# A change to a kernel

A Trainium2 kernel in raw Bass. Each change is traced through the code before it is run; then its result is given, and at the end why.

## The inputs

From the reference program:

~~~python
D_MODEL = 1024
BATCH = 1
SEQ = 256
DEPTH = 2
MEM_LEN = 256
CONV_CH = D_MODEL // 4
CONV_WIDTH = 31
CONV_PAD = (CONV_WIDTH - 1) // 2
DIFF_HEADS = 4
DIFF_W = D_MODEL // 2
DIFF_DV = DIFF_W // DIFF_HEADS
DIFF_DH = DIFF_DV // 2
DIFF_QK_W = DIFF_HEADS * 2 * DIFF_DH
MEM_HEADS = 4
MEM_W = D_MODEL // 4
MEM_DH = MEM_W // MEM_HEADS
MIX_W = CONV_CH + DIFF_W + MEM_W
IN_W = 2 * CONV_CH + 2 * DIFF_QK_W + DIFF_W + MEM_W
D_FF = 4 * D_MODEL
N_BUCKETS = 32
MAX_DISTANCE = 128
Q_BLOCK = 128
ALPHA = (2.0 * DEPTH) ** 0.25
BETA = (8.0 * DEPTH) ** -0.25
LN_EPS = 1e-5
DEPTH_2 = 1
CHUNK = 64
EPS = 1e-6
ATTN_HEADS = 16
HEAD_DIM = 64
Q_RANK = 256
KV_RANK = 128
IDX_HEADS = 16
IDX_DIM = 64
TOPK_MAX = 256
NUM_BUCKETS = 32
D_INNER = 2 * D_MODEL
SSD_HEADDIM = 64
SSD_HEADS = D_INNER // SSD_HEADDIM
SSD_GROUPS = 8
D_STATE = 128
CONV_W = 4
CONV_DIM = D_INNER + 2 * SSD_GROUPS * D_STATE
D_FF_2 = -(-8 * D_MODEL // (3 * 256)) * 256
IN_COLS = int(sum(IN_SIZES))
def setup_inputs(seed=0):
    out = dict(first_inputs(seed))
    for name, value in second_inputs(seed + 1).items():
        if name != "x":
            out[name + "_2"] = value
    return out
def setup_inputs(seed=0):
    import zlib
    import numpy as np
    out = dict(_drawn_inputs(seed))
    spreads = {}
    factors = {'conv_b': 7.12,
     'conv_ln_g': 8.0,
     'conv_ln_b': 8.0,
     'lambda_q1': 3.715,
     'lambda_k1': 3.048,
     'lambda_q2': 4.105,
     'lambda_k2': 4.213,
     'diff_norm_g': 8.0,
     'post_norm_mix_2': 3.797,
     'pre_norm_ffn_2': 2.833,
     'post_norm_ffn_2': 4.113,
     'q_norm_2': 5.859,
     'kv_norm_2': 8.0,
     'rel_bias_2': 4.253,
     'kidx_norm_2': 6.589,
     'conv_b_2': 8.0,
     'd_skip_2': 3.568,
     'ssd_norm_2': 4.002}
    for name, (base, spread) in spreads.items():
        noise = np.random.default_rng([zlib.crc32(name.encode()), seed]).standard_normal(out[name].shape)
        drawn = base * np.exp(spread * noise) if base else spread * noise
        out[name] = __import__('jax').numpy.asarray(drawn.astype(out[name].dtype))
    for name, factor in factors.items():
        out[name] = (out[name] * factor).astype(out[name].dtype)
    return out
~~~

## The kernel

This version passes the check below. Parts that the changes do not touch are left out, as marked.

~~~python
from contextlib import ExitStack
import numpy as np
import concourse.bass as bass
from concourse import mybir
ALU = mybir.AluOpType
ACT = mybir.ActivationFunctionType
F32 = mybir.dt.float32
I32 = mybir.dt.int32
X = mybir.AxisListType.X
P = 128
T = 256
TT = T // P
D = 1024
DC = D // P
DEPTH = 2
FF = 4 * D
FC = FF // P
TAPS = 31
PAD = TAPS // 2
ALPHA = (2.0 * DEPTH) ** 0.25
LN_EPS = 1e-5
RMS_EPS = 1e-6
RING = 3
ACCS = 4
UCOLS = 512
UROWS = 8
LAYER_UNITS = 30
ADA_AFTER = range(1, 7)
ADA_FIRST = 10
LAYER_ACCS = 44
ACT_STEPS = 4
DVE_STEPS = 150
STEPS = 12
DIFF_STEPS = 8
HEAD_ACCS = 16
LAYER_ROWS = {"b_in": (0, 18), "conv_b": (18, 2), "conv_ln_g": (20, 2), "conv_ln_b": (22, 2), "b_out": (24, 8),
              "ln1_g": (32, 8), "ln1_b": (40, 8), "ln2_g": (48, 8), "ln2_b": (56, 8), "diff_norm_g": (64, 1),
              "conv_w": (65, 62)}
SHARED_ROWS = {"emb_ln_g": (0, 8), "emb_ln_b": (8, 8), "ada_b_2": (16, 48), "pre_norm_mix_2": (64, 8),
               "post_norm_mix_2": (72, 8), "pre_norm_ffn_2": (80, 8), "post_norm_ffn_2": (88, 8),
               "q_norm_2": (96, 2), "kv_norm_2": (98, 1), "ssd_norm_2": (99, 16), "c_2": (115, 8)}
def layer_units():
    units = [("w_mem_kv", 0, 8, 0, 512)]
    units += [("w_in", 0, 8, c, min(UCOLS, 2304 - c)) for c in range(0, 2304, UCOLS)]
    units += [("w_out", 0, 8, c, UCOLS) for c in range(0, D, UCOLS)]
    for j in range(FF // UCOLS):
        units += [("w_up", 0, 8, j * UCOLS, UCOLS)]
        if j in ADA_AFTER:
            units += [("ada_w_2", 0, 8, (j - ADA_AFTER[0]) * UCOLS, UCOLS)]
    units += [("w_down", k, 8, c, UCOLS) for c in range(0, D, UCOLS) for k in range(0, FC, UROWS)]
    assert len(units) == LAYER_UNITS
    return units
TAPS2 = 4
HEADS2 = 16
SSD_HEADS = 32
SSD_GROUPS = 8
INNER = 2 * D
FF2 = 2816
FC2 = FF2 // P
TOPK = 64
STEPS2 = 16
KEPT = 384
FLOOR = -3.0e38
OUT = -1.0e30
COL_Z, COL_XBC, COL_DT, COL_GA, COL_GB = 464, 2512, 6608, 6640, 7664
def block_units():
    def cols(name, first, n, kn=8):
        return [[(name, 0, kn, c, UCOLS, 0)] for c in range(first, first + n, UCOLS)]
# ... lines 69 to 78 left out
BLOCK_UNITS = block_units()
def arrived(n):
    before = 16 * DEPTH * LAYER_UNITS // RING
    return before + 16 * sum(len(BLOCK_UNITS[m]) for m in range(n % RING, n + 1, RING))
class Steps:
    def __init__(self, engine, semaphore, per_layer):
        self.engine, self.semaphore, self.per_layer = engine, semaphore, per_layer
        self.layer, self.n = 0, 0
    def start(self, layer):
        self.layer, self.n = layer, 0
    def begin_layers(self, layer):
        self.before, self.layer, self.n = self.n, layer, self.n
    def end_layers(self):
        assert self.n - self.before == self.per_layer, (self.n - self.before, "linked steps of a layer")
        self.layer, self.n = DEPTH, self.before
    def mark(self, ins):
        self.n += 1
        ins.then_inc(self.semaphore, 1)
    def sync(self, back=0):
        self.engine.wait_ge(self.semaphore, self.layer * self.per_layer + self.n - back)
    def link(self, ins):
        self.mark(ins)
        self.sync()
def build(nc, a, out, stop=None):
    with ExitStack() as ctx:
        def sb(name, shape, dt=F32):
            return ctx.enter_context(nc.sbuf_tensor(name, shape, dt))
        def sem(name):
            return ctx.enter_context(nc.semaphore(name))
# ... lines 108 to 118 left out
        ysq = sb("ysq", [P, DC, T])
# ... lines 120 to 192 left out
        prow = small[:, 0:3, :].rearrange("p a (b c) -> p (a b) c", c=P)
# ... lines 194 to 204 left out
        strips = nc.dram_tensor("strips", (4 * P * 2 * T + T,), F32).ap()
        acc = [ctx.enter_context(nc.psum_tensor(f"acc{i}", [P, 2, T], F32)) for i in range(ACCS)]
        scr = [ctx.enter_context(nc.psum_tensor(f"scr{i}", [P, 2, T], F32)) for i in range(2)]
        ptb = ctx.enter_context(nc.psum_tensor("ptb", [P, 4, P], F32))
        pvb = ctx.enter_context(nc.psum_tensor("pvb", [P, 2, P], F32))
        consts_in, x_in, mem_in, small_in, bias_out, bias_in = map(sem, (
            "consts_in", "x_in", "mem_in", "small_in", "bias_out", "bias_in"))
# ... lines 212 to 220 left out
        x_ready = sem("x_ready")
# ... lines 222 to 232 left out
        y_ready, sq_ready, st_ready, var_ready, rstd_ready, yn_ready = map(sem, (
            "y_ready", "sq_ready", "st_ready", "var_ready", "rstd_ready", "yn_ready"))
        out_ready, stored = sem("out_ready"), sem("stored")
        pos_in, consts2_in, adm_ready = sem("pos_in"), sem("consts2_in"), sem("adm_ready")
        xsq_ready, h2_ready, lat_sq, lat_rstd, lat_ready = map(sem, ("xsq_ready", "h2_ready", "lat_sq", "lat_rstd", "lat_ready"))
# ... lines 238 to 244 left out
            "gate_used", "ys_ready", "zy_ready", "zsq_ready", "gy_ready", "mix2_ready"))
        xres_ready, hf_ready, fin_ready, msq_ready = map(sem, ("xres_ready", "hf_ready", "fin_ready", "msq_ready"))
        units = layer_units()
        block = ctx.enter_context(nc.Block())
        def rows_of(name, dram):
            return dram.rearrange("(r p) -> r p", p=P)
        SMALL_DMAS = 2 * len(LAYER_ROWS) + len(SHARED_ROWS) + 4
        def layer_rows(queue, l):
            for name, (r, n) in LAYER_ROWS.items():
                src = a[name][l]
                if name == "conv_w":
                    src = src.rearrange("t (c p) -> (t c) p", p=P)
                else:
                    src = src.rearrange("(r p) -> r p", p=P)
                queue.dma_start(prow[r:r + n, l, :], src).then_inc(small_in, 16)
        @block.sync
        def _(sp):
            sp.sem_inc(used, RING)
            sp.dma_start(xtok, a["x"][0].rearrange("(t p) d -> p t d", p=P)).then_inc(x_in, 16)
            sp.dma_start(mtok, a["mem"][0].rearrange("(t p) d -> p t d", p=P)).then_inc(mem_in, 16)
            sp.dma_start(ident[:, :], a["k_ident"]).then_inc(consts_in, 16)
            sp.dma_start(ones[:, :, :], a["k_ones"]).then_inc(consts_in, 16)
            sp.dma_start(oneh, a["k_onehot"]).then_inc(consts_in, 16)
            sp.dma_start(tab1[:, :], a["rel_bias"]).then_inc(consts_in, 16)
            sp.dma_start(lam[:, :, 2:4], a["k_lam"]).then_inc(lam_in, 16)
            for i, name in enumerate(("lambda_q1", "lambda_k1", "lambda_q2", "lambda_k2")):
                sp.dma_start(lqk[:, i, :], a[name].rearrange("(o l) d -> o (l d)", o=1).broadcast_to([P, DEPTH * 64]))\
                    .then_inc(lam_in, 16)
            layer_rows(sp, 1)
            for name, (r, n) in SHARED_ROWS.items():
                src = a[name].rearrange("b (r p) -> (b r) p", p=P) if name == "c_2" else a[name].rearrange("(r p) -> r p", p=P)
                sp.dma_start(prow[r:r + n, 2, :], src).then_inc(small_in, 16)
            sp.dma_start(prow[:, 3, :], a["conv_w_2"].rearrange("t (c p) -> (t c) p", p=P)).then_inc(small_in, 16)
            sp.dma_start(prow[0:32, 4, :], a["conv_b_2"].rearrange("(c p) -> c p", p=P)).then_inc(small_in, 16)
            for j in range(2):
                sp.dma_start(prow[32:33, 4, 64 * j:64 * j + 64], a["kidx_norm_2"].rearrange("(o d) -> o d", o=1))\
                    .then_inc(small_in, 16)
            with sp.Fori(0, DEPTH) as l:
                for n, (name, k0, kn, c0, cn) in enumerate(units):
                    s = n % RING
                    sp.wait_ge(used, l * LAYER_UNITS + n + 1)
                    whole = a[name].rearrange("k (l n) -> l k n", l=DEPTH) if name == "ada_w_2" else a[name]
                    src = whole[bass.ds(l, 1), k0 * P:(k0 + kn) * P, c0:c0 + cn]
                    sp.dma_start(ring[:, s, 0:kn, 0:cn], src.rearrange("o (k p) n -> p (o k) n", p=P))\
                        .then_inc(loaded[s], 16)
            for n, parts in enumerate(BLOCK_UNITS):
                s = n % RING
                sp.wait_ge(used, DEPTH * LAYER_UNITS + n + 1)
                flat = ring[:, s].rearrange("p k n -> p (k n)")
                for name, k0, kn, c0, cn, at_col in parts:
                    if name == "w_uv_2":
                        sp.dma_start(flat[:, 0:1024].rearrange("p (h d) -> p h d", d=64),
                                     a[name].rearrange("h c d -> c h d")).then_inc(loaded[s], 16)
                        continue
                    src = a[name][k0 * P:(k0 + kn) * P, c0:c0 + cn].rearrange("(k p) n -> p k n", p=P)
                    dst = ring[:, s, 0:kn, at_col:at_col + cn] if cn <= UCOLS else flat[:, 0:kn * cn].rearrange("p (k n) -> p k n", n=cn)
                    sp.dma_start(dst, src).then_inc(loaded[s], 16)
            for t in range(TT):
                sp.wait_ge(out_ready, 2 * t + 2)
                sp.dma_start(out[0, t * P:(t + 1) * P, :], otok[:, t, :]).then_inc(stored, 16)
            sp.wait_ge(stored, 16 * TT)
        @block.gpsimd
        def _(pool):
            for dst, name in ((tri, "k_tri"), (lo, "k_lo"), (diff, "k_diff"), (tab2, "rel_bias_2")):
                pool.dma_start(dst[:, :], a[name]).then_inc(consts2_in, 16)
            pool.dma_start(groups[:, :, :], a["k_groups"]).then_inc(consts2_in, 16)
            for i, name in enumerate(("dt_bias_2", "a_log_2", "d_skip_2")):
                pool.dma_start(per_head[:, i, :], a[name].rearrange("(o h) -> o h", o=1).broadcast_to([P, SSD_HEADS]))\
                    .then_inc(consts2_in, 16)
            positions = a["positions_2"]
            for g in range(4):
                pool.dma_start(posk[32 * g:32 * g + 32, :], positions[:, 64 * g:64 * g + 64].broadcast_to([32, 64])).then_inc(pos_in, 16)
            pool.dma_start(posq, positions.broadcast_to([P, T])).then_inc(pos_in, 16)
            for t in range(TT):
                pool.dma_start(post[:, t:t + 1], positions[:, t * P:(t + 1) * P].rearrange("o p -> p o")).then_inc(pos_in, 16)
            pool.wait_ge(drained, ACCS + 8)
            pool.dma_start(strips[0:4 * P * 2 * T].rearrange("(h p j) -> p h j", p=P, h=4), offs).then_inc(bias_out, 16)
            pool.wait_ge(bias_out, 16)
            for h in range(4):
                for t in range(TT):
                    first = h * P * 2 * T + T - 1 - t * P
                    src = strips[first:first + P * (2 * T - 1)].rearrange("(p j) -> p j", p=P)[:, 0:T]
                    pool.dma_start(bias1[:, h * TT + t, :], src).then_inc(bias_in, 16)
        @block.scalar
        def _(act):
            steps = Steps(act, act_seq, ACT_STEPS)
            act.sem_inc(drained, ACCS)
            act.sem_inc(pt_ready, 1)
            act.sem_inc(o_drained, 1)
            layer_rows(act, 0)
            bank = [0]
            def full():
                act.wait_ge(filled, steps.layer * LAYER_ACCS + bank[0] + 1)
                bank[0] += 1
                return acc[(bank[0] - 1) % ACCS]
            act.preload_act_table_set("natural_log_exp_and_others")
            for j in range(4):
                b = full()
# ... lines 343 to 359 left out
            for j in range(4):
                b = full()
                for i in range(2):
                    c = 2 * j + i
                    ins = act.activation(x[:, c, :], b[:, i, :], ACT.Identity, scale=pcol[:, 2, c:c + 1],
                                         bias=pcol[:, 2, 8 + c:9 + c])
                    ins.then_inc(drained if i else x_ready, 1)
            def exponentials(i):
                act.wait_ge(nm_ready, l * STEPS + i + 1)
                for j in range(2):
                    ins = act.activation(pr[:, i % 2, j, :], lg[:, i % 2, j, :], ACT.Exp, bias=nm[:, i % 2, j:j + 1],
                                         accum_out=zz[:, i % 2, j:j + 1])
                ins.then_inc(exp_done, 1)
            def weights_back(i, n):
                act.wait_ge(t_full, l * STEPS + i + 1)
                act.activation(pt[:, i % 2, 0:n, :], ptb[:, 0:n, :], ACT.Copy).then_inc(pt_ready, 1)
            def output_back(i):
                act.wait_ge(o_full, l * STEPS + i + 1)
                h, t = i // 2, i % 2
                dst = mixed[:, 2 + h, t * P:(t + 1) * P]
                if i < DIFF_STEPS:
                    ins = act.activation(dst, pvb[:, 0, :], ACT.Identity, bias=lcol[:, 2 + h:3 + h])
                else:
                    ins = act.activation(dst, pvb[:, 0, :], ACT.Copy)
                ins.then_inc(o_drained, 1)
                if i < DIFF_STEPS and t == 1:
                    act.wait_ge(o_drained, l * STEPS + i + 2)
                    act.activation(osq, mixed[:, 2 + h, :], ACT.Square).then_inc(osq_ready, 1)
            def slot(k):
                if k < STEPS:
                    exponentials(k)
                if 0 <= k - 1 < STEPS:
                    weights_back(k - 1, 2 if k - 1 < DIFF_STEPS else 4)
                if 0 <= k - 2 < STEPS:
                    output_back(k - 2)
            def norm_out(g0, b0, count):
                for c in range(DC):
                    act.wait_ge(yn_ready, count + c // 2 + 1)
                    act.activation(x[:, c, :], y[:, c, :], ACT.Identity, scale=pc[:, g0 + c:g0 + c + 1],
                                   bias=pc[:, b0 + c:b0 + c + 1]).then_inc(x_ready, 1)
            def statistics(which):
                b = full()
                act.activation(st[:, :, :], b[:, :, :], ACT.Copy).then_inc(drained, 1)
                act.wait_ge(var_ready, 2 * l + which + 1)
                steps.link(act.activation(stw[:, 0, :], stw[:, 0, :], ACT.Ln, bias=LN_EPS))
                act.activation(stw[:, 1, :], stw[:, 0, :], ACT.Exp, scale=-0.5).then_inc(rstd_ready, 1)
            def squares(which, j):
                act.wait_ge(y_ready, 8 * l + 4 * which + j + 1)
                act.activation(ysq[:, 2 * j:2 * j + 2, :], y[:, 2 * j:2 * j + 2, :], ACT.Square).then_inc(sq_ready, 1)
            with act.Fori(0, DEPTH) as l:
                steps.begin_layers(l)
                bank[0] = 0
                def full():
                    act.wait_ge(filled, l * LAYER_ACCS + HEAD_ACCS + bank[0] + 1)
                    bank[0] += 1
                    return acc[(bank[0] - 1) % ACCS]
                def biased(dst, src, col):
                    return act.activation(dst, src, ACT.Identity, bias=pc[:, col:col + 1])
                b = full()
# ... lines 419 to 504 left out
            DONE = HEAD_ACCS + ACCS + DEPTH * LAYER_ACCS
            def copied(dst, src, func=ACT.Copy, **more):
                act.activation(dst, src, func, **more).then_inc(drained, 1)
            def own_drain():
                act.wait_ge(drained, DONE + bank[0])
            def inverse_rms(eps=RMS_EPS):
                b = full()
                copied(stw[:, 0, :], b[:, 0, :], ACT.Ln, bias=eps)
                own_drain()
                act.activation(stw[:, 1, :], stw[:, 0, :], ACT.Exp, scale=-0.5).then_inc(rstd_ready, 1)
            def modulated(first, gain, shift):
                for c in range(DC):
                    act.wait_ge(yn_ready, first + c // 2 + 1)
                    act.activation(y[:, c, :], y[:, c, :], ACT.Identity, scale=mcol[:, gain, c:c + 1],
                                   bias=mod2[:, shift + c:shift + c + 1]).then_inc(h2_ready, 1)
            act.wait_ge(x_ready, 4 + 16 * DEPTH)
            act.wait_ge(consts2_in, 16 * 8)
            act.activation(expa[:, :], per_head[:, 1, :], ACT.Exp).then_inc(dt_exp, 1)
            for j in range(4):
                act.activation(ysq[:, 2 * j:2 * j + 2, :], x[:, 2 * j:2 * j + 2, :], ACT.Square).then_inc(xsq_ready, 1)
            inverse_rms()
            modulated(8 * DEPTH, 0, 0)
# ... lines 527 to 555 left out
            def index_relu(i):
                act.wait_ge(i_full, i + 1)
                if i >= 4:
                    act.wait_ge(relu_used, i - 3)
                act.activation(relu2[:, i % 4], scr[i % 2][:, :, :], ACT.Relu).then_inc(relu_ready, 1)
            def output_back2(i):
                act.wait_ge(o_full, DEPTH * STEPS + i + 1)
                t, j = i // 8, i % 8
                act.activation(q2[:, 2 * j:2 * j + 2, t * P:(t + 1) * P], pvb[:, :, :], ACT.Copy).then_inc(o_drained, 1)
            def slot2(k):
                if k < STEPS2:
                    exponentials(k)
                if 0 <= k - 1 < STEPS2:
                    weights_back(k - 1, 4)
                if 0 <= k - 2 < STEPS2:
                    output_back2(k - 2)
            for b2 in range(16):
# ... lines 573 to 576 left out
                if b2 >= 2:
                    act.wait_ge(pre_used, b2 - 1)
                copied(pre[:, b2 % 2, :, TAPS2 - 1:], b[:, :, :])
                if b2 < 4:
                    for i in range(4 * b2, 4 * b2 + 4):
                        index_relu(i)
            b = full()
            copied(dtv[:, :, :], b[:, :, 0:SSD_HEADS])
            act.wait_ge(dt_sum, 1)
            steps.link(act.activation(dte[:, :, :], dte[:, :, :], ACT.Exp, scale=-1.0))
            act.activation(dte[:, :, :], dte[:, :, :], ACT.Ln, bias=1.0).then_inc(dt_log, 1)
            for q in (2, 3, 0, 1):
                act.wait_ge(pre_used, 4 * (q + 1))
                act.activation(xbc[:, 8 * q:8 * q + 8, :], xbc[:, 8 * q:8 * q + 8, :], ACT.Silu).then_inc(silu_done, 1)
            act.preload_act_table_set("natural_log_exp_and_others")
            for j in range(4):
                copied(ysq[:, 2 * j:2 * j + 2, :], full()[:, :, :])
            for j in range(4):
                copied(ya[:, 2 * j:2 * j + 2, :], full()[:, :, :])
                if j == 1:
                    copied(acum[:, :, :], full()[:, :, 0:SSD_HEADS])
                if j == 3:
                    copied(acumT, full()[0:SSD_HEADS, 0, :])
            for t in range(TT):
                for j in range(4):
                    copied(xtok2[:, t, 512 * j:512 * j + 512], full()[:, :, :].rearrange("p a b -> p (a b)"))
            def decays(g):
                for u in range(2):
                    act.wait_ge(d_ready, 2 * g + u + 1)
                    act.activation(dec[:, 2 * u:2 * u + 2, :], dec[:, 2 * u:2 * u + 2, :], ACT.Exp).then_inc(dexp_ready, 1)
            decays(0)
            for g in range(SSD_GROUPS):
                b = full()
                if g < 4:
                    copied(sgb[:, 2 * g:2 * g + 2, :], b[:, :, :], ACT.Exp, scale=-1.0)
                else:
                    j = g - 4
# ... lines 614 to 619 left out
            def z_square(j):
                act.wait_ge(zy_ready, j + 1)
                act.activation(hid[:, 2 * j:2 * j + 2, :], ys[:, 2 * j:2 * j + 2, :], ACT.Square).then_inc(zsq_ready, 1)
# ... lines 623 to 652 left out
            for j in range(4):
                copied(y[:, 2 * j:2 * j + 2, :], full()[:, :, :])
                own_drain()
                act.activation(ysq[:, 2 * j:2 * j + 2, :], y[:, 2 * j:2 * j + 2, :], ACT.Square).then_inc(msq_ready, 1)
            inverse_rms()
            for t in range(TT):
# ... lines 659 to 663 left out
        def _(dve):
# ... lines 665 to 698 left out
            def logits(i):
                dve.wait_ge(s_full, l * STEPS + i + 1)
                if i < DIFF_STEPS:
                    bias = bias1[:, i:i + 1, :].broadcast_to([P, 2, T])
                    ins = stt(lg[:, i % 2, :, :], scr[i % 2][:, :, :], 64 ** -0.5, bias, ALU.mult, ALU.add)
                else:
                    ins = ts(lg[:, i % 2, :, :], scr[i % 2][:, :, :], 64 ** -0.5, None, ALU.mult)
                ins.then_inc(s_free, 1)
                dve.wait_ge(s_free, l * STEPS + i + 3)
                dve.tensor_reduce(nm[:, i % 2, :], lg[:, i % 2, :, :], X, ALU.max, negate=True).then_inc(nm_ready, 1)
# ... lines 709 to 721 left out
            def over(ap, n):
                return ap.unsqueeze(1).broadcast_to([P, n, T])
            def residual(j, value, count):
                dve.wait_ge(drained, value)
                pair = slice(2 * j, 2 * j + 2)
                stt(y[:, pair, :], x[:, pair, :], ALPHA, y[:, pair, :], ALU.mult, ALU.add).then_inc(y_ready, 1)
            def normalise(which, drained_value):
                dve.wait_ge(drained, drained_value)
                steps.link(tt(stw[:, 0, :], st[:, 0, :], st[:, 0, :], ALU.mult))
                tt(stw[:, 0, :], st[:, 1, :], stw[:, 0, :], ALU.subtract).then_inc(var_ready, 1)
                for j in range(4):
                    pair = slice(2 * j, 2 * j + 2)
                    steps.mark(tt(y[:, pair, :], y[:, pair, :], over(st[:, 0, :], 2), ALU.subtract))
                dve.wait_ge(rstd_ready, 2 * l + which + 1)
                for j in range(4):
                    pair = slice(2 * j, 2 * j + 2)
                    steps.sync(3 - j)
                    tt(y[:, pair, :], y[:, pair, :], over(stw[:, 1, :], 2), ALU.mult).then_inc(yn_ready, 1)
            dve.wait_ge(pos_in, 16 * 7)
            dve.wait_ge(consts2_in, 16 * 8)
            steps.mark(dve.tensor_copy(posqf[:, :], posq))
            steps.mark(dve.tensor_copy(thr[:, :], posk[:, :]))
            steps.sync()
            steps.mark(ts(thr[:, :], thr[:, :], lo[:, 0:1], None, ALU.subtract))
            steps.mark(ts(posq, posq, 6, None, ALU.arith_shift_right))
            steps.mark(ts(post[:, :], post[:, :], 6, None, ALU.arith_shift_right))
# ... lines 748 to 755 left out
            with dve.Fori(0, DEPTH) as l:
                steps.begin_layers(l)
                done = l * LAYER_ACCS + HEAD_ACCS + ACCS
                dve.wait_ge(x_ready, 16 * l + 4)
                dve.wait_ge(drained, done - 0)
                steps.mark(dve.tensor_copy(pc[:, 0:127], pcol[:, bass.ds(l, 1), 0:127].rearrange("p o c -> p (o c)")))
# ... lines 762 to 765 left out
                steps.sync()
                ts(lcol[:, 6:7], pc[:, 64:65], lc[:, 2:3], None, ALU.mult).then_inc(cur_ready, 1)
                dve.wait_ge(drained, done + 4)
                steps.link(ts(ce, ce, 1.0, None, ALU.add))
# ... lines 770 to 782 left out
                for k in range(STEPS + 1):
# ... lines 784 to 792 left out
                    if k == 5:
                        dve.wait_ge(drained, done + 14)
                        tt(cy, cy, over(cst[:, 0, :], 2), ALU.subtract).then_inc(csub, 1)
                    if k == 8:
                        dve.wait_ge(cstat, l + 1)
                        tt(cy, cy, over(cst[:, 1, :], 2), ALU.mult).then_inc(cnorm, 1)
                    if k == 10:
                        dve.wait_ge(cexp, l + 1)
                        steps.link(ts(ce, ce, 1.0, None, ALU.add))
                        steps.link(dve.reciprocal(ce, ce))
                        tt(mixed[:, 0:2, :], ca, ce, ALU.mult).then_inc(mix_ready, 1)
                for j in range(4):
                    residual(j, done + 19 + j, 0)
# ... lines 806 to 821 left out
            DONE = HEAD_ACCS + ACCS + DEPTH * LAYER_ACCS
            def bank_out(n):
                dve.wait_ge(drained, DONE + n)
            def times_rstd(dst, src, count):
                dve.wait_ge(rstd_ready, 2 * DEPTH + count)
                for j in range(4):
                    pair = slice(2 * j, 2 * j + 2)
                    tt(dst[:, pair, :], src[:, pair, :], over(stw[:, 1, :], 2), ALU.mult).then_inc(yn_ready, 1)
            dve.wait_ge(ada_back, DEPTH)
            steps.link(tt(mod2[:, :], mod[:, :, :].rearrange("p l c -> p (l c)"), pcol[:, 2, 16:64], ALU.add))
# ... lines 832 to 837 left out
            def bias_steps(ci):
                if ci >= 2:
                    dve.wait_ge(filled, HEAD_ACCS + DEPTH * LAYER_ACCS + 7 + 2 * (ci - 1))
                tt(steps_of[ci % 2], over(posqf[:, :], 8), thr[:, 8 * ci:8 * ci + 8].unsqueeze(2).broadcast_to([P, 8, T]),
                   ALU.is_le).then_inc(step_ready, 1)
# ... lines 843 to 877 left out
            def index_scores(i):
                t, j = i // 8, i % 8
                dve.wait_ge(relu_ready, i + 1)
                for m in range(2):
                    h = 2 * j + m
                    w = widx[:, t, h:h + 1]
                    if h == 0:
                        ins = ts(isc[:, t, :], relu2[:, i % 4, m, :], w, None, ALU.mult)
                    else:
                        steps.sync()
                        ins = stt(isc[:, t, :], relu2[:, i % 4, m, :], w, isc[:, t, :], ALU.mult, ALU.add)
                    if m == 0:
                        steps.mark(ins)
                    else:
                        ins.then_inc(relu_used, 1)
                        dve.wait_ge(relu_used, i + 1)
            def select(t):
                steps.link(tt(isc[:, t, :], isc[:, t, :], adm[:, t, :], ALU.mult))
                steps.link(ts(adm[:, t, :], adm[:, t, :], 1.0, -FLOOR, ALU.subtract, ALU.mult))
                steps.link(tt(isc[:, t, :], isc[:, t, :], adm[:, t, :], ALU.add))
                src = isc
                for r in range(TOPK // 8):
                    steps.link(dve.max(top[:, t, :], src[:, t, :]))
                    steps.link(dve.match_replace(out=iwork[:, t, :], in_to_replace=top[:, t, :], in_values=src[:, t, :],
                                                 imm_value=FLOOR))
                    src = iwork
                steps.link(tt(adm[:, t, :], isc[:, t, :], iwork[:, t, :], ALU.is_equal))
                steps.link(ts(adm[:, t, :], adm[:, t, :], OUT, None, ALU.mult))
            def logits2(i):
                t, j = i // 8, i % 8
                dve.wait_ge(s_full, DEPTH * STEPS + i + 1)
                stt(lg[:, i % 2, :, :], scr[i % 2][:, :, :], P ** -0.5, bias2[:, t, 2 * j:2 * j + 2, :], ALU.mult, ALU.add)\
                    .then_inc(s_free, 1)
                dve.wait_ge(s_free, DEPTH * STEPS + i + 3)
                steps.link(tt(lg[:, i % 2, :, :], lg[:, i % 2, :, :], over(adm[:, t, :], 2), ALU.add))
                dve.tensor_reduce(nm[:, i % 2, :], lg[:, i % 2, :, :], X, ALU.max, negate=True).then_inc(nm_ready, 1)
            for b2 in range(16):
                if b2 < 6:
                    conv2(b2)
                if b2 < 4:
                    for i in range(4 * b2, 4 * b2 + 4):
                        index_scores(i)
                if b2 in (2, 4):
                    select(b2 // 2 - 1)
                if 6 <= b2 < 15:
                    for i in range(2):
                        k = 2 * b2 - 12 + i
                        if k < STEPS2:
                            logits2(k)
                        if 0 <= k - 1 < STEPS2:
# ... lines 928 to 943 left out
            def differences(g):
                dve.wait_ge(cb_full, g + 1)
                tt(cbm[:, g % 2, :], ptb[:, :, :].rearrange("p a b -> p (a b)")[:, 0:KEPT], tri[:, :], ALU.mult).then_inc(cb_free, 1)
                for u in range(2):
                    dve.wait_ge(ab_full, 2 * g + u + 1)
                    for m in range(2):
                        h = 4 * g + 2 * u + m
                        ts(dec[:, 2 * u + m, 0:T], scr[u][:, m, :], acum[:, 0, h:h + 1], 0.0, ALU.subtract, ALU.min)
                        ins = ts(dec[:, 2 * u + m, T:KEPT], scr[u][:, m, P:T], acum[:, 1, h:h + 1], 0.0, ALU.subtract, ALU.min)
                    ins.then_inc(d_ready, 1)
            def matrices(g):
                dve.wait_ge(cb_free, g + 1)
                for u in range(2):
                    dve.wait_ge(dexp_ready, 2 * g + u + 1)
                    for m in range(2):
                        q = 2 * u + m
                        h = 4 * g + q
                        stt(mat[:, g % 2, q, 0:T], dec[:, q, 0:T], dtp[:, 0, h:h + 1], cbm[:, g % 2, 0:T], ALU.mult, ALU.mult)
                        ins = stt(mat[:, g % 2, q, T:KEPT], dec[:, q, T:KEPT], dtp[:, 1, h:h + 1], cbm[:, g % 2, T:KEPT],
                                  ALU.mult, ALU.mult)
                    ins.then_inc(m_ready, 1)
# ... lines 965 to 988 left out
            def gained(j):
                dve.wait_ge(zsq_ready, j + 1)
                for i in range(2):
                    c = 2 * j + i
                    ts(ys[:, c, :], ys[:, c, :], pcol[:, 2, 99 + c:100 + c], None, ALU.mult).then_inc(gy_ready, 1)
            for j in range(8):
                bank_out(88 + j)
# ... lines 996 to 998 left out
            gained(7)
            dve.wait_ge(rstd_ready, 2 * DEPTH + 2)
            for j in range(4):
                pair = slice(2 * j, 2 * j + 2)
# ... lines 1003 to 1005 left out
            for j in range(4):
                pair = slice(2 * j, 2 * j + 2)
                bank_out(96 + j if j < 2 else 97 + j)
                steps.link(tt(yb[:, pair, :], yb[:, pair, :], sgb[:, pair, :], ALU.mult))
                tt(ysq[:, pair, :], ya[:, pair, :], yb[:, pair, :], ALU.add).then_inc(mix2_ready, 1)
            def add_normalised(count, yn, gain, dst, done_sem):
                bank_out(count)
                times_rstd(y, y, yn)
                for c in range(DC):
                    dve.wait_ge(yn_ready, 8 * DEPTH + 4 * (yn - 2) + c // 2 + 1)
                    stt(dst[:, c, :], y[:, c, :], mcol[:, gain, c:c + 1], x[:, c, :], ALU.mult, ALU.add).then_inc(done_sem, 1)
# ... lines 1017 to 1025 left out
        def _(pe):
# ... lines 1027 to 1029 left out
            def mm(dst, w, m, start, stop):
                ins = pe.matmul(dst, w, m, start=start, stop=stop, skip_group_check=True)
                if to_release[0] and not stop:
                    to_release[0] -= 1
                    ins.then_inc(used, 1)
                return ins
            def head_bank():
                b = acc[bank[0] % ACCS]
                pe.wait_ge(drained, bank[0] + 1)
                bank[0] += 1
                return b
# ... lines 1041 to 1049 left out
            for h in range(4):
                b = head_bank()
                pe.matmul(b[:, :, :], tab1[:, h:h + 1].broadcast_to([32, P]), oneh, start=True, stop=True)\
                  .then_inc(filled, 1)
            pe.wait_ge(small_in, 16 * SMALL_DMAS)
            b = head_bank()
            for i in range(2):
                ins = pe.transpose(b[:, i, 0:127], prow[0:127, i, :], ident[0:127, 0:127])
            ins.then_inc(filled, 1)
            for i, n in ((2, 123), (3, 128), (4, 33)):
                b = head_bank()
                pe.transpose(b[:, 0, 0:n], prow[0:n, i, :], ident[0:n, 0:n]).then_inc(filled, 1)
            pe.wait_ge(xtok_ready, TT)
            for j in range(4):
# ... lines 1064 to 1069 left out
            def scores(i):
                pe.wait_ge(s_free, l * STEPS + i + 1)
                h, t = i // 2, i % 2
                q = qT[:, h] if i < DIFF_STEPS else qmT[:, h - 4]
                for j in range(2):
                    ins = pe.matmul(scr[i % 2][:, j, :], q[:, t * P:(t + 1) * P], kz[:, j, h, :], start=True, stop=True)
                ins.then_inc(s_full, 1)
            def transposes(i, pairs):
                pe.wait_ge(at_ready, l * STEPS + i + 1)
                pe.wait_ge(pt_ready, l * STEPS + i + 1)
                for j in range(pairs):
                    for kt in range(TT):
                        ins = pe.transpose(ptb[:, 2 * j + kt, :], at[:, i % 2, j, kt * P:(kt + 1) * P], ident[:, :])
                ins.then_inc(t_full, 1)
# ... lines 1084 to 1099 left out
            def slot(k):
                if k == 0:
                    scores(0)
                if k + 1 < STEPS:
                    scores(k + 1)
                if 0 <= k - 1 < STEPS:
                    transposes(k - 1, 1 if k - 1 < DIFF_STEPS else 2)
                if 0 <= k - 2 < STEPS:
                    values(k - 2)
            pe.wait_ge(zeroed, 2)
            with pe.Fori(0, DEPTH) as l:
# ... lines 1111 to 1113 left out
                def free_bank():
                    pe.wait_ge(drained, done + bank[0] + 1)
                    bank[0] += 1
                    return acc[(bank[0] - 1) % ACCS]
                def ready(n):
                    pe.wait_ge(drained, done + ACCS + n)
                def next_unit():
                    n = units_done[0]
                    pe.wait_ge(loaded[n % RING], 16 * (LAYER_UNITS // RING * l + n // RING + 1))
                    units_done[0] += 1
                    return ring[:, n % RING]
                def features(w, tiles, moving):
                    for j in range(0, len(tiles), 2):
                        b = free_bank()
                        for i, c in enumerate(tiles[j:j + 2]):
                            for k in range(DC):
                                ins = mm(b[:, i, :], w[:, k, c * P:(c + 1) * P], moving[:, k, :], k == 0, k == DC - 1)
                        ins.then_inc(filled, 1)
                if True:
                    w = next_unit()
                    features(w, [0, 1], memT)
                    b = free_bank()
                    for t in range(TT):
# ... lines 1137 to 1139 left out
                    to_release[0] += 1
                pe.wait_ge(x_ready, 16 * l + 4)
                ready(0)
                for _ in range(3):
                    features(next_unit(), [0, 1, 2, 3], x)
                    to_release[0] += 1
                for k in range(STEPS + 2):
# ... lines 1147 to 1183 left out
                            ins = pe.matmul(b[:, 0, :], ones[:, 1, :], csq[:, c, :], start=c == 0, stop=c == 1)
                        ins.then_inc(filled, 1)
                    if k >= 11:
                        if k == 11:
                            ws = [next_unit(), next_unit()]
                            bs = [free_bank() for _ in range(4)]
                        for n, c in {11: ((1, 2), (2, 3)), 12: ((3, 4), (4, 0), (4, 1)), 13: ((5, 5), (5, 6), (5, 7))}[k]:
                            pe.wait_ge(mix_ready, 5 * l + n)
                            if c == 6:
                                pe.wait_ge(o_drained, STEPS * (l + 1) + 1)
                            for j in range(DC):
                                ins = mm(bs[j // 2][:, j % 2, :], ws[j // 4][:, c, j % 4 * P:(j % 4 + 1) * P],
                                         mixed[:, c, :], c == 2 and j % 2 == 0, c == 7)
                                if c == 7 and j % 2:
                                    ins.then_inc(filled, 1)
                        if k == 13:
                            to_release[0] += 2
                def statistics(which):
                    b = free_bank()
                    for c in range(DC):
                        pe.wait_ge(sq_ready, 8 * l + 4 * which + c // 2 + 1)
                        mm(b[:, 0, :], ones[:, 0, :], y[:, c, :], c == 0, False)
                        ins = mm(b[:, 1, :], ones[:, 0, :], ysq[:, c, :], False, c == DC - 1)
                    ins.then_inc(filled, 1)
                statistics(0)
                for u in range(FF // UCOLS):
                    if u == 0:
                        pe.wait_ge(x_ready, 16 * l + 4 + 8)
                    features(next_unit(), [0, 1, 2, 3], x)
                    to_release[0] += 1
                    if u in ADA_AFTER:
                        j = u - ADA_AFTER[0]
                        assert units_done[0] == ADA_FIRST + 2 * j
                        w = next_unit()
                        pe.wait_ge(ada_summed, len(ADA_AFTER) * l + j + 1)
                        for c in range(4):
                            ins = pe.matmul(ptb[:, 0, 4 * j + c:4 * j + c + 1], w[:, 0, c * P:(c + 1) * P], sumcol[:, :],
# ... lines 1221 to 1244 left out
            done = DEPTH * LAYER_ACCS + HEAD_ACCS
            def next_unit():
                n = units_done[0]
                pe.wait_ge(loaded[n % RING], arrived(n))
                units_done[0] += 1
                return ring[:, n % RING]
            def mean_squares(semaphore, first, per, src, chunks, which=0, col=0, b=None, last=True):
                if b is None:
                    b = free_bank()
                for c in range(chunks):
                    if semaphore is not None:
                        pe.wait_ge(semaphore, first + c // per + 1)
                    ins = mm(b[:, col, :], ones[:, which, :], src[:, c, :], c == 0, c == chunks - 1)
                if last:
                    ins.then_inc(filled, 1)
                return b
            pe.wait_ge(consts2_in, 16 * 8)
            mean_squares(xsq_ready, 0, 2, ysq, DC)
            pe.wait_ge(h2_ready, DC)
            w = next_unit()
            features(w, [0, 1], y)
            b = free_bank()
            for k in range(DC):
                mm(b[:, 0, :], w[:, k, 256:384], y[:, k, :], k == 0, k == DC - 1)
            for half in range(2):
                for k in range(DC):
                    ins = mm(b[64 * half:64 * half + 64, 1, :], w[:, k, 384:448], y[:, k, :], k == 0, k == DC - 1)
# ... lines 1272 to 1310 left out
            def index_scores(i):
                t, j = i // 8, i % 8
                if i == 0:
                    pe.wait_ge(s_free, DEPTH * STEPS + 2)
                    ready(36)
                if i >= 2:
                    pe.wait_ge(relu_ready, i - 1)
                for m in range(2):
                    ins = pe.matmul(scr[i % 2][:, m, :], qi2[:, j, t * P:(t + 1) * P], kiz[:, m, :], start=True, stop=True)
                ins.then_inc(i_full, 1)
            def scores2(i):
                t, j = i // 8, i % 8
                pe.wait_ge(s_free, DEPTH * STEPS + i + 1)
                if i < 2:
                    pe.wait_ge(relu_ready, 16)
                for m in range(2):
                    ins = pe.matmul(scr[i % 2][:, m, :], q2[:, 2 * j + m, t * P:(t + 1) * P], kvn[:, :], start=True, stop=True)
                ins.then_inc(s_full, 1)
            def values2(i):
                pe.wait_ge(pt_ready, DEPTH * STEPS + i + 2)
                pe.wait_ge(o_drained, DEPTH * STEPS + i + 1)
                for m in range(2):
                    for kt in range(TT):
                        ins = pe.matmul(pvb[:, m, :], kvtok[:, kt, :], pt[:, i % 2, 2 * m + kt, :], start=kt == 0, stop=kt == 1)
                ins.then_inc(o_full, 1)
# ... lines 1336 to 1434 left out
            for u in range(4):
                features(next_unit(), [0, 1, 2, 3], y)
                to_release[0] += 1
            def long_product(src, chunks, per_unit, semaphore, per):
                bs = [free_bank() for _ in range(2)]
                for k0 in range(0, chunks, per_unit):
                    w = next_unit()
                    for k in range(min(per_unit, chunks - k0)):
                        kk = k0 + k
                        pe.wait_ge(semaphore, kk // per + 1)
                        for j in range(4):
                            ins = mm(bs[j // 2][:, j % 2, :], w[:, k, j * P:(j + 1) * P], src[:, kk, :],
                                     kk == 0 and j % 2 == 0, kk == chunks - 1)
                            if kk == chunks - 1 and j % 2:
                                ins.then_inc(filled, 1)
                    to_release[0] += 1
# ... lines 1451 to 1453 left out
            pe.wait_ge(mix2_ready, 4)
            for u in range(2):
                features(next_unit(), [0, 1, 2, 3], ysq)
                to_release[0] += 1
            mean_squares(msq_ready, 0, 2, hid, DC)
            mean_squares(xsq_ready, 4, 2, hid[:, 8:16, :], DC)
            pe.wait_ge(h2_ready, 2 * DC)
            for j in range(FC2 // 2):
                w = next_unit()
                features(w, [0, 1, 2, 3], y)
                to_release[0] += 1
            for half in range(2):
                long_product(hid2, FC2, 8, hf_ready, 2)
            mean_squares(msq_ready, 4, 2, ysq, DC)
            for t in range(TT):
                for j in range(2):
# ... lines 1470 to 1476 left out
def constants():
# ... lines 1478 to 1493 left out
    b2 = (r2 > 0) * half + np.where(n < exact, n, np.minimum(large, half - 1))
# ... lines 1495 to 1506 left out
    return {"k_tri": tri, "k_lo": np.tile(lo, 4)[:, None].copy(), "k_diff": np.tile(diff, (1, 4)),
            "k_groups": np.broadcast_to(group, (P, 4, HEADS2)).astype(np.float32), "k_ident": np.eye(P, dtype=np.float32), "k_ones": ones, "k_onehot": onehot, "k_lam": lam}
def kernel(**inputs):
# ... lines 1510 to 1513 left out
    for name, value in list(inputs.items()) + list(constants().items()):
        value = np.ascontiguousarray(value)
        arrays[f"in_{name}"] = value
        a[name] = nc.dram_tensor(f"in_{name}", value.shape, mybir.dt.from_np(value.dtype), kind="ExternalInput").ap()
    out = nc.dram_tensor("out_0", (1, T, D), F32, kind="ExternalOutput").ap()
# ... lines 1519 to 1522 left out
~~~

## The check

Each version is built for the chip and then run in the instruction-level simulator with its race detector on. The run must end, and the outputs must be finite and agree with the reference within bounds. A version can fail by a data race, a semaphore race, a deadlock, NaN or inf, wrong values, a read of memory that it has not written, or a refusal by the build. The simulator fills memory that was never written with NaN and refuses most reads of bytes that still belong to an earlier tile.

## Change 1, to the kernel above

~~~diff
--- before.py
+++ after.py
@@ -248,15 +248,7 @@
         block = ctx.enter_context(nc.Block())
         def rows_of(name, dram):
             return dram.rearrange("(r p) -> r p", p=P)
-        SMALL_DMAS = 2 * len(LAYER_ROWS) + len(SHARED_ROWS) + 4
-        def layer_rows(queue, l):
-            for name, (r, n) in LAYER_ROWS.items():
-                src = a[name][l]
-                if name == "conv_w":
-                    src = src.rearrange("t (c p) -> (t c) p", p=P)
-                else:
-                    src = src.rearrange("(r p) -> r p", p=P)
-                queue.dma_start(prow[r:r + n, l, :], src).then_inc(small_in, 16)
+        SMALL_DMAS = len(LAYER_ROWS) + len(SHARED_ROWS) + 4
         @block.sync
         def _(sp):
             sp.sem_inc(used, RING)
@@ -270,7 +262,6 @@
             for i, name in enumerate(("lambda_q1", "lambda_k1", "lambda_q2", "lambda_k2")):
                 sp.dma_start(lqk[:, i, :], a[name].rearrange("(o l) d -> o (l d)", o=1).broadcast_to([P, DEPTH * 64]))\
                     .then_inc(lam_in, 16)
-            layer_rows(sp, 1)
             for name, (r, n) in SHARED_ROWS.items():
                 src = a[name].rearrange("b (r p) -> (b r) p", p=P) if name == "c_2" else a[name].rearrange("(r p) -> r p", p=P)
                 sp.dma_start(prow[r:r + n, 2, :], src).then_inc(small_in, 16)
@@ -331,7 +322,12 @@
             act.sem_inc(drained, ACCS)
             act.sem_inc(pt_ready, 1)
             act.sem_inc(o_drained, 1)
-            layer_rows(act, 0)
+            for name, (r, n) in LAYER_ROWS.items():
+                if name == "conv_w":
+                    src = a[name].rearrange("l t (c p) -> (t c) l p", p=P)
+                else:
+                    src = a[name].rearrange("l (r p) -> r l p", p=P)
+                act.dma_start(prow[r:r + n, 0:DEPTH, :], src).then_inc(small_in, 16)
             bank = [0]
             def full():
                 act.wait_ge(filled, steps.layer * LAYER_ACCS + bank[0] + 1)
@@ -582,15 +578,14 @@
                         index_relu(i)
             b = full()
             copied(dtv[:, :, :], b[:, :, 0:SSD_HEADS])
+            for j in range(4):
+                copied(ysq[:, 2 * j:2 * j + 2, :], full()[:, :, :])
             act.wait_ge(dt_sum, 1)
             steps.link(act.activation(dte[:, :, :], dte[:, :, :], ACT.Exp, scale=-1.0))
             act.activation(dte[:, :, :], dte[:, :, :], ACT.Ln, bias=1.0).then_inc(dt_log, 1)
-            for q in (2, 3, 0, 1):
+            for q in range(4):
                 act.wait_ge(pre_used, 4 * (q + 1))
                 act.activation(xbc[:, 8 * q:8 * q + 8, :], xbc[:, 8 * q:8 * q + 8, :], ACT.Silu).then_inc(silu_done, 1)
-            act.preload_act_table_set("natural_log_exp_and_others")
-            for j in range(4):
-                copied(ysq[:, 2 * j:2 * j + 2, :], full()[:, :, :])
             for j in range(4):
                 copied(ya[:, 2 * j:2 * j + 2, :], full()[:, :, :])
                 if j == 1:
@@ -600,6 +595,7 @@
             for t in range(TT):
                 for j in range(4):
                     copied(xtok2[:, t, 512 * j:512 * j + 512], full()[:, :, :].rearrange("p a b -> p (a b)"))
+            act.preload_act_table_set("natural_log_exp_and_others")
             def decays(g):
                 for u in range(2):
                     act.wait_ge(d_ready, 2 * g + u + 1)
@@ -729,13 +725,17 @@
                 dve.wait_ge(drained, drained_value)
                 steps.link(tt(stw[:, 0, :], st[:, 0, :], st[:, 0, :], ALU.mult))
                 tt(stw[:, 0, :], st[:, 1, :], stw[:, 0, :], ALU.subtract).then_inc(var_ready, 1)
-                for j in range(4):
+                def centred(j):
                     pair = slice(2 * j, 2 * j + 2)
                     steps.mark(tt(y[:, pair, :], y[:, pair, :], over(st[:, 0, :], 2), ALU.subtract))
-                dve.wait_ge(rstd_ready, 2 * l + which + 1)
+                centred(0)
                 for j in range(4):
+                    if j + 1 < 4:
+                        centred(j + 1)
+                    if j == 0:
+                        dve.wait_ge(rstd_ready, 2 * l + which + 1)
                     pair = slice(2 * j, 2 * j + 2)
-                    steps.sync(3 - j)
+                    steps.sync(1 if j + 1 < 4 else 0)
                     tt(y[:, pair, :], y[:, pair, :], over(stw[:, 1, :], 2), ALU.mult).then_inc(yn_ready, 1)
             dve.wait_ge(pos_in, 16 * 7)
             dve.wait_ge(consts2_in, 16 * 8)
@@ -796,7 +796,7 @@
                     if k == 8:
                         dve.wait_ge(cstat, l + 1)
                         tt(cy, cy, over(cst[:, 1, :], 2), ALU.mult).then_inc(cnorm, 1)
-                    if k == 10:
+                    if k == STEPS:
                         dve.wait_ge(cexp, l + 1)
                         steps.link(ts(ce, ce, 1.0, None, ALU.add))
                         steps.link(dve.reciprocal(ce, ce))
@@ -917,8 +917,8 @@
                 if b2 < 4:
                     for i in range(4 * b2, 4 * b2 + 4):
                         index_scores(i)
-                if b2 in (2, 4):
-                    select(b2 // 2 - 1)
+                if b2 in (2, 3):
+                    select(b2 - 2)
                 if 6 <= b2 < 15:
                     for i in range(2):
                         k = 2 * b2 - 12 + i
@@ -1122,11 +1122,13 @@
                     pe.wait_ge(loaded[n % RING], 16 * (LAYER_UNITS // RING * l + n // RING + 1))
                     units_done[0] += 1
                     return ring[:, n % RING]
-                def features(w, tiles, moving):
+                def features(w, tiles, moving, written=None):
                     for j in range(0, len(tiles), 2):
                         b = free_bank()
                         for i, c in enumerate(tiles[j:j + 2]):
                             for k in range(DC):
+                                if written is not None and j == 0 and i == 0:
+                                    pe.wait_ge(written[0], written[1] + k + 1)
                                 ins = mm(b[:, i, :], w[:, k, c * P:(c + 1) * P], moving[:, k, :], k == 0, k == DC - 1)
                         ins.then_inc(filled, 1)
                 if True:
@@ -1187,7 +1189,7 @@
                         if k == 11:
                             ws = [next_unit(), next_unit()]
                             bs = [free_bank() for _ in range(4)]
-                        for n, c in {11: ((1, 2), (2, 3)), 12: ((3, 4), (4, 0), (4, 1)), 13: ((5, 5), (5, 6), (5, 7))}[k]:
+                        for n, c in {11: ((1, 2), (2, 3)), 12: ((3, 4), (4, 5)), 13: ((5, 0), (5, 1), (5, 6), (5, 7))}[k]:
                             pe.wait_ge(mix_ready, 5 * l + n)
                             if c == 6:
                                 pe.wait_ge(o_drained, STEPS * (l + 1) + 1)
@@ -1207,9 +1209,7 @@
                     ins.then_inc(filled, 1)
                 statistics(0)
                 for u in range(FF // UCOLS):
-                    if u == 0:
-                        pe.wait_ge(x_ready, 16 * l + 4 + 8)
-                    features(next_unit(), [0, 1, 2, 3], x)
+                    features(next_unit(), [0, 1, 2, 3], x, (x_ready, 16 * l + 4) if u == 0 else None)
                     to_release[0] += 1
                     if u in ADA_AFTER:
                         j = u - ADA_AFTER[0]
@@ -1260,9 +1260,8 @@
                 return b
             pe.wait_ge(consts2_in, 16 * 8)
             mean_squares(xsq_ready, 0, 2, ysq, DC)
-            pe.wait_ge(h2_ready, DC)
             w = next_unit()
-            features(w, [0, 1], y)
+            features(w, [0, 1], y, (h2_ready, 0))
             b = free_bank()
             for k in range(DC):
                 mm(b[:, 0, :], w[:, k, 256:384], y[:, k, :], k == 0, k == DC - 1)
@@ -1457,10 +1456,9 @@
                 to_release[0] += 1
             mean_squares(msq_ready, 0, 2, hid, DC)
             mean_squares(xsq_ready, 4, 2, hid[:, 8:16, :], DC)
-            pe.wait_ge(h2_ready, 2 * DC)
             for j in range(FC2 // 2):
                 w = next_unit()
-                features(w, [0, 1, 2, 3], y)
+                features(w, [0, 1, 2, 3], y, (h2_ready, DC) if j == 0 else None)
                 to_release[0] += 1
             for half in range(2):
                 long_product(hid2, FC2, 8, hf_ready, 2)
~~~

### Trace

1. The diff, in order.
 - `SMALL_DMAS` and the per-layer row loads: `prow`, `small_in`; `layer_rows` goes, and ACT issues one DMA per name for both layers.
 - ACT after the conv banks: the four `ysq` drains move before the `dt_sum` wait, Silu runs in order 0..3, and the table preload moves behind the `xtok2` drains.
 - DVE `normalise`: centring and scaling of `y` pairs are interleaved (`dve` step semaphore, `yn_ready`).
 - DVE conv gate product: from k == 10 to k == STEPS (`ce`, `mixed[:, 0:2]`, `mix_ready`).
 - `select`: from b2 in (2, 4) to (2, 3) (`isc`, `adm`, `iwork`, `top`).
 - PE `features`: optional wait per chunk, used on `x_ready` and twice on `h2_ready`.
 - PE output projection: chunk order and `mix_ready` numbers.

2. Row loads. For `b_in`, source `(2, 2304)` becomes `r l p` = 18 x 2 x 128 and the destination `prow[0:18, 0:2, :]` is 18 x 2 x 128. For `conv_w`, `"l t (c p) -> (t c) l p"`: t steps 256, c steps 128 with count 2, so `(t c)` merges into 62 steps of 128. The shape is 62 x 2 x 128 and matches `prow[65:127, 0:2, :]`. `diff_norm_g` gives 1 x 2 x 128. Dim 0 is still the partition; the layer index is a step inside the row. The innermost run stays 128 contiguous floats.

3. Count on `small_in`. `LAYER_ROWS` has 11 names, `SHARED_ROWS` has 11, and the extra loads are `conv_w_2`, `conv_b_2` and two of `kidx_norm_2`: 4. Total 26, and `SMALL_DMAS` = 11 + 11 + 4 = 26. The PE waits for the full 16 * 26, so no partial count is trusted. Rows 0..126 of both layers are written before `prow[0:127, i, :]` is transposed.

4. `normalise`. Let B be the count after the link. `centred(0)` makes B+1 and `centred(1)` B+2. At j=0, `steps.sync(1)` waits B+1: pair 0 is centred. At j=1, `centred(2)` makes B+3 and the wait is B+2: pair 1 is done. At j=2, `centred(3)` makes B+4 and the wait is B+3. At j=3, `sync(0)` waits B+4. Every scaling follows its own centring through a semaphore, which is what the Trainium skill (VectorE, DRAIN) demands for a same-engine read after write. Marks per call stay at 1 + 4, so the `end_layers` total of 150 is kept. `rstd_ready` is still waited for before the first read of `stw[:, 1, :]`. `var_ready` is signalled before any centring, so ACT is not held.

5. Conv gate and `mix_ready`. Old waits put chunks 2, 3, 4 at 1, 2, 3, conv at 4 and chunk 5 at 5. New waits put chunk 5 at 4 and chunks 0, 1 at 5. Does head 3 increment before the conv product now? The old conv at k == 10 was the fourth increment, so head 3's was issued later, and `for j in range(4): residual(...)` follows the loop directly. The only room in the loop is lines 784 to 792, which stand ahead of the `k == 5` block; at k = 12 they still precede the `k == STEPS` block. So head 3 is issued before conv, whichever k it uses. `range(STEPS + 1)` reaches 12, so the block runs once per layer.

6. Does the PE wait in a circle? PE k=12 runs `slot(12)` first: `transposes(11)`, `values(10)`. Then it waits for 5l+4. DVE's k=12 work depends on transposes and exponentials issued by then. PE k=13 waits 5l+5 after `slot(13)` with `values(11)`. DVE reaches conv needing only `cexp`, which it already needed at k=10. The residual waits come after the product. No cycle appears. Chunks covered: 2, 3, 4, 5, 0, 1, 6, 7. Start stays on c == 2 with even j, so one bit clear per bank happens first; c == 7 remains last and still carries `filled`. The `o_drained` wait at c == 6 still precedes 6 and 7. The number of links is unchanged.

7. `select`. At b2=2, `index_scores` has run i=0..11, and `select(0)` needs 0..7. At b2=3, i=12..15 run first, then `select(1)` needs 8..15. Each score call ends in `dve.wait_ge(relu_used, i + 1)`, so i=15 has finished, closing the read of `isc[:, 1, :]`. `logits2` starts at b2=6, later than both. The marks commute.

8. `features` on x. Wait value at chunk k is 16l+4+k+1: 5, 8 and 12 at l=0 for k=0, 3, 7. `norm_out` increments once per c in order, from base 4 (the embedding leaves one increment per pair). Chunk k is written when the count reaches 4+k+1. Later tiles follow k=7 of the first tile, which needed 12, the old value. `free_bank()` is now taken before the wait; ACT drains the statistics bank before `norm_out`, so the free bank does not depend on this wait.

9. `features` on y. `modulated` increments `h2_ready` per c after writing `y[:, c, :]`. First call waits 1..8, second 9..16. The direct matmuls on `w[:, k, 256:384]` come after count 8. Ring release rides on later matmuls, which complete in order.

10. ACT drains of `ysq`. Bank order is unchanged: dt, four `ysq`, four `ya` with `acum` and `acumT` between. So `drained` numbering for DVE's `bank_out` holds. ACT now needs four `filled` before `dt_exp`/`dt_log` work. Could the PE need `dt_log` first? The first bank built from the dt result appears as `acum` after `ya` j=1, behind the `ysq` banks in `full()` order; no printed wait ahead of the `ysq` banks names dt. The PE's lines there are left out, as is any alias of `ysq` used by `conv2`; no conclusion is drawn from them.

11. Silu order. `pre_used` waits become 4, 8, 12, 16 for chunks 0-7 .. 24-31, each covering its own conv banks. `silu_done` = 2 used to mean chunks 16..31 and now means 0..15; only 4 means the same. The consumers' waits on `silu_done` are in lines left out. This is the one count whose meaning changes without a printed consumer.

12. Preload. Between Silu and the new place only Copy drains run, and the Trainium skill (ScalarE table sets) puts copy in every set. The Exp in `decays(0)` comes after the preload.

13. Weighing. Counts, shapes and orders on printed lines all close. The riskiest printed access is chunk 5 under 5l+4, closed by the place of lines 784 to 792 before the `k == STEPS` block. What remains is an early read of `xbc` if a hidden consumer trusts a partial `silu_done`; the printed lines show no such wait. The forecast is that the version passes.

Verdict before the run: it passes the check (chance of passing: 74 in 100).

### Result

The version passed the check.

## Why change 1 passed

A near version failed with a data race:

~~~text
RaceCondition: Single-core race (core 0)
WRITE(y) without proper synchronization with prior op READ(y) which is PE instruction #1834, but this WRITE is only synchronized with PE instructions through #1825.
Prior Instruction I-4975 :  PE Matmult out=[dt.float32@acc1_set+256:[[512, 128], [1, 256]]] in=[dt.float32@y_set:[[2048, 128], [1, 256]], dt.float32@ring_set+128:[[12288, 128], [1, 128]]] start_tensor_calc=True stop_tensor_calc=False tile_size=(128, 128) tile_position=(0, 0) 
[cut]
~~~

From that version to this one:

~~~diff
--- before.py
+++ after.py
@@ -1123,5 +1123,4 @@
                     units_done[0] += 1
                     return ring[:, n % RING]
-                chunk_ready = x_ready
                 def features(w, tiles, moving, written=None):
                     for j in range(0, len(tiles), 2):
@@ -1130,5 +1129,5 @@
                             for k in range(DC):
                                 if written is not None and j == 0 and i == 0:
-                                    pe.wait_ge(chunk_ready, written + k + 1)
+                                    pe.wait_ge(written[0], written[1] + k + 1)
                                 ins = mm(b[:, i, :], w[:, k, c * P:(c + 1) * P], moving[:, k, :], k == 0, k == DC - 1)
                         ins.then_inc(filled, 1)
@@ -1211,5 +1210,5 @@
                 statistics(0)
                 for u in range(FF // UCOLS):
-                    features(next_unit(), [0, 1, 2, 3], x, 16 * l + 4 if u == 0 else None)
+                    features(next_unit(), [0, 1, 2, 3], x, (x_ready, 16 * l + 4) if u == 0 else None)
                     to_release[0] += 1
                     if u in ADA_AFTER:
@@ -1263,5 +1262,5 @@
             mean_squares(xsq_ready, 0, 2, ysq, DC)
             w = next_unit()
-            features(w, [0, 1], y, 0)
+            features(w, [0, 1], y, (h2_ready, 0))
             b = free_bank()
             for k in range(DC):
@@ -1460,5 +1459,5 @@
             for j in range(FC2 // 2):
                 w = next_unit()
-                features(w, [0, 1, 2, 3], y, DC if j == 0 else None)
+                features(w, [0, 1, 2, 3], y, (h2_ready, DC) if j == 0 else None)
                 to_release[0] += 1
             for half in range(2):
~~~

The easiest place to break is the first block product. The change drops `pe.wait_ge(h2_ready, DC)` and relies on the per-chunk wait in `features`, called as `features(w, [0, 1], y, (h2_ready, 0))`. ACT's `modulated` increments `h2_ready` once per chunk after writing `y[:, c, :]`, so waits of 1 to 8 cover chunks 0 to 7. The second tile follows the wait for 8. The second call waits 9 to 16, through base `DC`.

The near version waited on `x_ready` with the same numbers. ACT had already waited for `x_ready` 4 + 16 * 2 = 36 before the squares that `mean_squares` needs, so waits of 1 to 16 were already met and ordered nothing. The PE could read `y` before it was rewritten.

The message's read fits that call: `acc1_set+256`, `ring_set+128`, start set, `y` chunk 0, meaning tile c = 1, k = 0, in ring slot 0 after the statistics bank. The unordered write is likely DVE's `times_rstd` or ACT's `modulated`; the text is cut. The second call had the same flaw, not run separately. The deciding rule comes from code and message: a wait orders a read behind its data's write only if an increment it waits for follows that write.

The trace in hindsight. The forecast was right. Step 9 decided it: `h2_ready` follows each write of `y[:, c, :]`, with waits 1 to 8 and 9 to 16.

Step 10 is false in "ACT now needs four `filled` before `dt_exp`/`dt_log` work": `dt_exp` is incremented with `expa`, long before the moved drains, so only the `dt_log` path is delayed. It also puts `acumT` "between"; it follows the last `ya` bank.

Step 6 rested on left-out lines for the place of `slot` on the PE, step 5 for head 3's increment, and step 10 for the PE's bank order and for `ysq`. Step 11 left the readers of `silu_done` open. The pass shows no race or deadlock there in the simulator; the chip is not run.

To carry over. When one whole-tensor wait becomes per-chunk waits in a shared helper, check at every call that the awaited increment follows that chunk's write, and that the semaphore's count cannot already stand at the awaited value before that write.
